# Transformer block: retention, latent attention, merge and MLP, with seven-product matmul steps

A Trainium2 kernel in Tile, and a series of changes to it. Each change is traced through the code, then its result is given.

The kernel runs a whole block on 256 tokens. Weights stream in by DMA into `raw` tiles, ScalarE and VectorE split them into `hi` and `lo` parts, and TensorE multiplies three combinations of those parts into PSUM. Large activations share the six slots of tag `act16`, and the eight PSUM banks are shared by `pmm` and `pat`. Long products are lists of parts: an `Eight` block makes plain products, while a `Seven` block makes seven products from combined forms, whose activation side is kept in sets such as those in `combs`. Tracked reads and writes of tiles order the engines, and `later` delays small pieces of work by a count of parts.

## The inputs

The reference program's inputs, by name, type and shape:

~~~text
x: float32 [1, 256, 2048]
positions: int32 [1, 256]
norm_mix_g: float32 [1, 2048]
w_in: float32 [1, 2048, 11328]
ret_norm_g: float32 [1, 2048]
w_ret_o: float32 [1, 2048, 2048]
q_a_norm_g: float32 [1, 512]
w_q_b: float32 [1, 512, 3072]
kv_a_norm_g: float32 [1, 512]
w_kv_b: float32 [1, 512, 4096]
w_mla_o: float32 [1, 2048, 2048]
w_out: float32 [1, 2048, 2048]
norm_mlp_g: float32 [1, 2048]
w_up: float32 [1, 2048, 8192]
w_down: float32 [1, 8192, 2048]
norm_f_g: float32 [2048]
~~~

## The kernel

This version passes the check below. Parts that the changes do not touch are left out, as marked.

~~~python
import itertools
import math
from contextlib import ExitStack
import numpy as np
import concourse.bass as bass
import concourse.bacc as bacc
import concourse.tile as tile
from concourse import mybir
from concourse._compat import with_exitstack
from concourse.bass_utils import run_bass_kernel_spmd
F32 = mybir.dt.float32
F32R = mybir.dt.float32r
BF16 = mybir.dt.bfloat16
I32 = mybir.dt.int32
AF = mybir.ActivationFunctionType
ALU = mybir.AluOpType
P = 128
S = 256
D = 2048
KT = D // P
LORA = 512
LT = LORA // P
RH = 8
MH = 16
CHUNK = 64
DFF = 8192
FT = DFF // P
SU = 3
SJ = KT // 2
ST = SU * 1024 // P
EARLY, LATE = 6, 2
AHEAD = 4
PAIRED = 6
MAKE = 9, 2 * EARLY + 18
SUMS = (4, 7, 10), (0, 1, 2)
MANUAL = {getattr(mybir.EngineType, n) for n in ('Activation', 'DVE', 'PE', 'SP', 'Pool')}
SSF = 68
DP = FT // 2
KP = KT // 2
XC = 2, 10
EARLIES = 7, 15, 60
SEVEN = {"rg": ((2, 4, 5),), "rv": ((2, 4, 5), (2, 4, 5)), "gr": ((1, 3, 5, 6), (2, 4, 5)), "yr": ((2, 4, 5), (2, 4, 5)), "gm": ((3, 5, 6), (2, 4, 5))}
DS = (3, 6, 8, 11, 13, 16, 18, 20, 22, 24, 26), (3, 5, 7, 9, 11, 13, 15, 17, 19, 21, 23, 25, 27)
FINAL, FORDER, FSETS, HEAD, MAKE0 = (4, 5), (0, 1, 2, 3, 6, 4, 5, 7), 8, 3, 35
WHOLE = (14, 17, 20, 23, 26, 30, 31, 8, 9, 10, 11)
EVERY = 3
FETCH = 3, 6, 10, 13, 16
KEPT = 3
MORE = 3
EPS = 1e-6
QK_SCALE = float(192.0 ** -0.5)
LOWEST = -3.4e38
WARM = 8
MASKED = -3.0e38
MAGIC = 12582912.0
# ... lines 56 to 59 left out
PI_F = 3.1415925
V_MIX, V_RET, V_QA, V_KV, V_MLP, V_INV = 0, 16, 32, 36, 40, 56
N_VEC = 60
FIRSTS = 6
XN = (9, 13)
ANGLES = (0,) * 6 + (2,) * 8 + (0, 0)
FILL = 1, 1, 1, 1, 1, 1, 1, 1
LEAD = S + FIRSTS * P
C_ID, C_MASK = 0, 128
N_CONST = 512
# ... lines 70 to 77 left out
def _rope_cols():
# ... lines 79 to 82 left out
    c[:, 0] = np.tile(inv64, 2)
    c[:, 1] = np.tile(inv32, 4)
# ... lines 85 to 99 left out
def block_kernel(ctx: ExitStack, tc: tile.TileContext, A):
    nc = tc.nc
    V, SC, G, PE = nc.vector, nc.scalar, nc.gpsimd, nc.tensor
    act = ctx.enter_context(tc.tile_pool(name="act", bufs=6))
    wp = ctx.enter_context(tc.tile_pool(name="wp", bufs=3))
    cp = ctx.enter_context(tc.tile_pool(name="cp", bufs=1))
    pmm = ctx.enter_context(tc.tile_pool(name="pmm", bufs=4, space=bass.MemoryType.PSUM))
    pat = ctx.enter_context(tc.tile_pool(name="pat", bufs=4, space=bass.MemoryType.PSUM))
    def big(name, dt=F32, shape=(P, KT, S)):
        return act.tile(list(shape), dt, tag="act16", name=name)
    class Pair:
        def __init__(self, name):
            self.t = [big(f"{name}{i}", F32R, (P, KT // 2, 2, S)) for i in range(2)]
        def both(self, k):
            return self.t[k // 8][:, k % 8].rearrange("p j n -> p (j n)")
        def hi(self, k, sl=slice(None)):
            return self.t[k // 8][:, k % 8, 0, sl]
        def lo(self, k, sl=slice(None)):
            return self.t[k // 8][:, k % 8, 1, sl]
        def span(self, k, n):
            b = self.t[k // 8][:, k % 8 : k % 8 + n]
            return b[:, :, 0], b[:, :, 1]
    class Lora:
        def __init__(self, t):
            self.t = t
        def both(self, k):
            return self.t[:, k].rearrange("p j n -> p (j n)")
        def hi(self, k, sl=slice(None)):
            return self.t[:, k, 0, sl]
        def lo(self, k, sl=slice(None)):
            return self.t[:, k, 1, sl]
    def mmps(name):
        return pmm.tile([P, 512], F32, tag="mm", name=name)
    def atps(name):
        return pat.tile([P, 512], F32, tag="at", name=name)
    uid = [0]
    def wtile(kind, shape):
        uid[0] += 1
        dt, bufs = (F32, 5) if kind == "raw" else (F32R, 4)
        return wp.tile(shape, dt, tag=kind, bufs=bufs, name=f"{kind}{uid[0]}")
# ... lines 140 to 148 left out
    HK = KT // 2
# ... lines 150 to 187 left out
    PRODUCTS = ((3, 0, 0), (4, 0, 1), (2, 1, 0), (5, 1, 1), (6, 2, 0), (1, 2, 1), (7, 3, 0))
    def combine(pair, j, o, pool=None):
        n = o.shape[1]
        if pool:
            x, q = (
                pool.tile([P, n, 2, 2, P], F32, tag=f"mix{i}", bufs=1, name=f"mix{i}{uid[0]}_{j}") for i in range(2)
            )
            q = q.rearrange("p j k t n -> p j (k t) n")
        else:
            x, q = wtile("raw", [P, n, 2, 2, P]), wtile("raw", [P, n, 4, P])
        hi, lo = pair.span(2 * j, 2 * n)
        V.tensor_tensor(
            out=x.rearrange("p j k t n -> p (j k) (t n)"), in0=hi.bitcast(F32), in1=lo.bitcast(F32), op=ALU.add
        )
        a11, a12, a21, a22 = (x[:, :, k, t] for t in range(2) for k in range(2))
        a2, a5, a6, a4 = (q[:, :, f] for f in range(4))
        yield
        V.tensor_tensor(out=a2, in0=a11, in1=a12, op=ALU.subtract)
        V.tensor_tensor(out=a5, in0=a11, in1=a21, op=ALU.subtract)
        yield
        V.tensor_tensor(out=a6, in0=a2, in1=a21, op=ALU.subtract)
        V.tensor_tensor(out=a4, in0=a6, in1=a22, op=ALU.add)
        yield
        split(o[:, :, 0], o[:, :, 1], q)
    class Combos:
        FORM = {2: 0, 5: 1, 6: 2, 4: 3}
        RAW = {1: (1, 0), 3: (0, 1), 7: (1, 1)}
        def __init__(self, name, pair):
            self.name, self.pair, self.t = name, pair, []
# ... lines 217 to 228 left out
    env = {}
    def rings(pool, more, sraw, forms, big=None):
        slot[0] = -1
        env.update(pool=pool, more=more, sraw=sraw, forms=forms, big=big)
    def pair(shape):
# ... lines 234 to 241 left out
        return [
            pool.tile(shape, F32R, tag=f"more{kind}", bufs=more, name=f"more{kind}{uid[0]}_{slot[0]}")
            for kind in ("hi", "lo")
        ]
    class Step:
# ... lines 247 to 249 left out
        def load(self, part):
            if part:
                return
            self.rb = wtile("raw", [P, 2, 512])
            if env["sraw"]:
                self.ra = env["pool"].tile([P, 2, 512], F32, tag="sraw", bufs=2, name=f"sraw{uid[0]}")
            else:
                self.ra = wtile("raw", [P, 2, 512])
            nc.sync.dma_start(self.ra, self.src[:, :2])
            nc.sync.dma_start(self.rb, self.src[:, 2:])
            forms = env["forms"]
            self.fa, self.fb = (forms[:, (2 * self.j + i) % forms.shape[1]] for i in range(2))
        def prep(self, part):
            if part == 0:
                V.tensor_tensor(
                    out=self.fa, in0=self.rb[:, 1:].to_broadcast([P, 2, 512]), in1=self.ra, op=ALU.add
                )
                self.middle()
            r = (self.ra, self.fa, self.fb, self.rb[:, :1])[part]
            hi, lo = pair([P, r.shape[1], 512])
            split(hi, lo, r)
            self.ws[part] = hi, lo
            if part == 0:
                V.tensor_tensor(out=self.fb[:, 0], in0=self.fa[:, 0], in1=self.ra[:, 1], op=ALU.add)
                V.tensor_tensor(out=self.fb[:, 1], in0=self.fb[:, 0], in1=self.rb[:, 0], op=ALU.add)
        def middle(self):
            pass
        def mm(self, part):
            if part == 0 and self.j == 0:
                self.qs.update({f: (mmps if f in (3, 4, 2, 5) else atps)(f"zs{uid[0]}{f}") for f in (3, 4, 2, 5, 6, 1, 7)})
            if part == 1:
                self.between()
            hi, lo = self.ws.pop(part)
            first, last = self.j == 0, self.j == SJ - 1
            for f, i, o in PRODUCTS:
                if i == part:
                    ah, al = self.x.get(f, self.j)
                    q = self.qs[f]
                    PE.matmul(q, ah, hi[:, o], start=first, stop=False)
                    PE.matmul(q, al, hi[:, o], start=False, stop=False)
                    PE.matmul(q, ah, lo[:, o], start=False, stop=last)
            if part == 3 and last:
                self.end()
    ROLE = {(0, 0): 0, (0, 1): 1, (1, 0): 4, (1, 1): 7}
# ... lines 294 to 311 left out
    class Tokens:
        def __init__(self, pair, j, sets):
            self.pair, self.j, self.sets = pair, j, sets
        direct = False
        def load(self):
            pass
# ... lines 318 to 326 left out
    class Eight:
        def __init__(self, banks, src, h, into=None):
            self.banks, self.src, self.h, self.into, self.raw, self.ws = banks, src, h, into, {}, {}
        def load(self, part):
            if part == self.h.direct:
                self.h.load()
            self.raw[part] = wtile("raw", [P, 2, 512])
            nc.sync.dma_start(self.raw[part], self.src[:, 1:3] if part else self.src[:, 0::3])
        def prep(self, part):
            if part == 0:
                self.h.prep()
            if self.into:
                if part == 0:
                    self.over = big(f"over{uid[0]}", F32R, (P, 2, 2, 2, 512))
                hi, lo = self.over[:, part, 0], self.over[:, part, 1]
            else:
                hi, lo = pair([P, 2, 512])
            split(hi, lo, self.raw.pop(part))
            self.ws[part] = hi, lo
# ... lines 346 to 349 left out
        def mm(self, part):
            for t in range(2):
                for c in range(2):
                    self.add(part, t, c)
            self.ws.pop(part)
            self.after(part)
        def after(self, part):
            pass
    class Seven(Step):
# ... lines 359 to 361 left out
        def load(self, part):
            if part == 0:
                self.h.load()
            super().load(part)
        def prep(self, part):
            if part == 0:
                self.h.mix()
                self.h.prep()
            super().prep(part)
        def middle(self):
            self.h.cut()
        def mm(self, part):
            hi, lo = self.ws.pop(part)
            for f, i, o in PRODUCTS:
                if i == part:
                    self.banks.add(f, self.h.get(f), (hi[:, o], lo[:, o]))
            if part == 3 and self.end:
                self.end()
    def partial(banks, tmp):
        q = banks.q
        def tt(o, a, b, op):
            V.tensor_tensor(out=o, in0=a, in1=b, op=op)
# ... lines 384 to 400 left out
    def stream(parts, after):
        loaded = prepped = 0
        for n, (it, h) in enumerate(parts):
# ... lines 404 to 412 left out
            soon(n)
    def product(parts, name, src, x, sets, tmp, at, done, order):
        count = sum(isinstance(p, Seven) for p, h in parts if h == 0)
        for half in range(len(at)):
# ... lines 417 to 460 left out
    def join(out, ps):
        t = rope_pool.tile([P, S], F32, tag="join", bufs=2, name="join")
        SC.copy(t, ps[:, S:])
        V.tensor_tensor(out=out, in0=ps[:, :S], in1=t, op=ALU.add)
    def joined(ps):
        t = rope_pool.tile([P, S], F32, tag="val", bufs=2, name="val")
        join(t, ps)
        return t
    def split(hi, lo, val, scale=None):
        if scale is None:
            SC.copy(hi, val)
            V.tensor_tensor(out=lo, in0=val, in1=hi.bitcast(F32), op=ALU.subtract)
        else:
            SC.activation(hi, val, AF.Copy, scale=scale)
            V.scalar_tensor_tensor(
                lo, in0=val, scalar=scale, in1=hi.bitcast(F32), op0=ALU.mult, op1=ALU.subtract
            )
    ones = cp.tile([P, P], F32, name="ones")
    G.memset(ones, 1.0)
    negh = cp.tile([P, 2], F32, name="negh")
    G.memset(negh, -0.5)
    halfpi = cp.tile([P, 1], F32, name="halfpi")
    G.memset(halfpi, math.pi / 2.0)
    warm = cp.tile([P, 1], F32, name="warm")
    rctx = ExitStack()
    rope_pool = rctx.enter_context(tc.tile_pool(name="rope", bufs=2))
    cold = rope_pool.tile([P, 512], BF16, tag="cold", bufs=1, name="cold")
    V.memset(cold, 0.0)
    xctx = ExitStack()
    xcp = xctx.enter_context(tc.tile_pool(name="xcp", bufs=1))
    xc = xcp.tile([P, 3, 2, 4, P], F32R, name="xc")
    ictx = ExitStack()
    ip = ictx.enter_context(tc.tile_pool(name="ip", bufs=1))
# ... lines 494 to 498 left out
    lead0 = ip.tile([P, N_VEC + LEAD], F32, name="lead0")
    vec0 = lead0[:, :N_VEC]
    x = Pair("x")
    posi = ip.tile([P, S], I32, name="posi")
    xn = ip.tile([P, 2, D], F32, name="xn")
    ssx = ip.tile([P, 2], F32, name="ssx")
    con = cp.tile([P, N_CONST], F32, name="con")
# ... lines 506 to 508 left out
    vec = cp.tile([P, N_VEC], F32, name="vec")
    posf = ip.tile([P, S], F32, name="posf")
    turned = [[ip.tile([P, S], F32, name=f"{n}{j}") for n in ("ang", "kk")] for j in range(2)]
# ... lines 512 to 578 left out
    early = ip.tile([P, FIRSTS, S], F32, name="early")
    for j in range(FIRSTS):
        join(early[:, j], firsts[j])
    rx = cp.tile([P, 2], F32, name="rx")
    rms(rx, ssx, D, 2)
    rr = ip.tile([P, 2, P], F32, name="rr")
# ... lines 585 to 589 left out
    rxb = rope_pool.tile([P, S], F32, tag="rxb", bufs=1, name="rxb")
    V.tensor_copy(rxb, pb[:, :S])
    tabs = []
    def table(j):
        ang, kk = turned[j]
        sgn = vec[:, V_INV + 2 + j : V_INV + 3 + j]
        cos, sin = (
            (ip if j == 0 else rope_pool).tile([P, S], F32, tag=f"{name}{j}", bufs=1, name=f"{name}{j}")
# ... lines 598 to 607 left out
    def rope(out, ps, cos, sin, step):
        n = ps.shape[1]
        tmp = rope_pool.tile([P, n, S], F32, tag="rope", bufs=1, name="rope")
# ... lines 611 to 622 left out
    class Turned:
        def __init__(self, u):
            self.u, self.raw, self.ws = u, {}, {}
        def load(self, part):
            self.raw[part] = wtile("raw", [P, HK, P])
            nc.sync.dma_start(self.raw[part], A["w_rqk"][self.u][:, part * HK : (part + 1) * HK])
        def prep(self, part):
            hi, lo = pair([P, HK, P])
            split(hi, lo, self.raw.pop(part))
            self.ws[part] = hi, lo
        def mm(self, part):
            if part == 0:
                self.ps = atps(f"qk{self.u}")
            w = self.ws.pop(part)
            t_pass1(self.ps, w, x, part * HK, HK, part == 0)
            t_pass2(self.ps, w, x, part * HK, HK, part == 1)
            if part:
                h, i = divmod(self.u, 2)
                if i == 0:
                    vals[h] = rope_pool.tile([P, 2, S], F32, tag="val", bufs=2, name=f"val{h}")
                join(vals[h][:, i], self.ps)
                if i:
                    later.append([1, lambda: rope(qk[:, :, h], vals.pop(h), *tabs[0], 64)])
    vals = {}
    rv = big("rv", shape=(P, 2, D))
    def tokens(out, act):
# ... lines 649 to 652 left out
        return done
    def run(parts, after=lambda n: None):
        with tc.manual_schedule(engines=MANUAL):
            stream(parts, after)
            while later:
                soon(0)
    def room(name, more, sraw, big=None):
        ctx = ExitStack()
        pool = ctx.enter_context(tc.tile_pool(name=name, bufs=1))
        tmp = pool.tile([P, 4, 512], F32, name=f"{name}sums")
        rings(pool, more, sraw, pool.tile([P, 2, 2, 512], F32, name=f"{name}forms"), big)
# ... lines 664 to 674 left out
    def gates(banks, t, c, col):
        if col not in sgs:
            sgs[col] = rp.tile([P, 2, 512], F32, tag="sg", bufs=2, name=f"sg{col}")
# ... lines 678 to 682 left out
    def after(n):
        nonlocal making, rp, lpool
        if n == heads_at:
            ictx.close()
            lpool = lp.enter_context(tc.tile_pool(name="lp", bufs=1))
            rp = rctx2.enter_context(tc.tile_pool(name="rp", bufs=1))
        if n in XC:
            i = 2 * XC.index(n)
            making = combine(x, i, xc[:, i : min(i + 2, 3)], ip)
        next(making, None)
        if n in EARLIES:
            h = EARLIES.index(n)
            rope(qk[:, :, h], early[:, 2 * h : 2 * h + 2], *tabs[0], 64)
# ... lines 696 to 706 left out
    kpe = rope_pool.tile([P, S], F32, tag="kpe", bufs=1, name="kpe")
    def lora_norm(s, parts):
        n = len(parts) // 2
        cn = lpool.tile([P, 2, LORA], F32, name="cn1") if s else None
        cn = [
            cn[:, t] if s else rope_pool.tile([P, LORA], F32, tag="val", bufs=2, name=f"cn0{t}") for t in range(2)
        ]
        ss = lpool.tile([P, 2, 32], F32, name=f"ss{s}")[:, :, :n]
# ... lines 715 to 719 left out
        r = lpool.tile([P, 64], F32, name=f"rc{s}")[:, :2]
# ... lines 721 to 744 left out
    def compress():
# ... lines 746 to 754 left out
        cns["kn"] = lpool.tile([P, 2, 2, 64], F32, name="kn")
# ... lines 756 to 781 left out
    if True:
        preps, sds, ons = {}, {}, {}
        def ret_gates():
            for g in range(2, RH // 2):
# ... lines 786 to 792 left out
                sgs[g] = rp.tile([P, 2, 512], F32, tag="sg", bufs=2, name=f"sg{g}")
# ... lines 794 to 796 left out
        def ret_prep(h):
            q, k = qk[:, 0, h], qk[:, 1, h]
            qs = rp.tile([P, 2, S], F32R, tag="qs", bufs=2, name=f"qs{h}")
            ks = rp.tile([P, 2, P], F32R, tag="ks", bufs=2, name=f"ks{h}")
            vs = rp.tile([P, 2, 2, S], F32R, tag="vs", bufs=2, name=f"vs{h}")
# ... lines 802 to 804 left out
            dec = rp.tile([P, 256], F32, tag="dec", bufs=2, name=f"dec{h}")
            nc.sync.dma_start(dec, A["dec"][:, h])
            preps[h] = qs, ks, vs, dec
        def ret_scores(h):
# ... lines 809 to 813 left out
            sd = rp.tile([P, 384], F32, tag="sd", bufs=2, name=f"sd{h}")
            V.tensor_tensor(out=sd[:, :S], in0=pS[:, :S], in1=dec, op=ALU.mult)
            V.tensor_tensor(out=sd[:, S:], in0=pS[:, S:384], in1=dec[:, :P], op=ALU.mult)
            sp = rp.tile([P, 2, 384], F32R, tag="sp", bufs=2, name=f"sp{h}")
            split(sp[:, 0], sp[:, 1], sd)
            sds[h] = sp
        def ret_values(h):
# ... lines 821 to 828 left out
            on = rp.tile([P, 2, S], F32, tag="on", bufs=3, name=f"on{h}")
            mv = rp.tile([P, 2, 2], F32, tag="mv", bufs=2, name=f"mv{h}")
            rs = rp.tile([P, 2], F32, tag="rs", bufs=2, name=f"rsd{h}")
            for t in range(2):
                st = rp.tile([P, 6], F32, tag="st", bufs=2, name=f"st{h}{t}")
# ... lines 834 to 837 left out
            nb = rp.tile([P, 2], F32, tag="nb", bufs=2, name=f"nb{h}")
# ... lines 839 to 881 left out
    yc = kp.tile([P, max(map(len, SEVEN["yr"])), 2, 4, P], F32R, name="yc")
    xd = kp.tile([P, 1, 2, 4, P], F32R, name="xd")
# ... lines 884 to 895 left out
    def after(n):
        nonlocal gm, cc, turning
        if n == 1:
            cns[0] = lora_norm(0, [(t, 0, pcq[t]) for t in range(2)])
        elif n == gm_at:
            cc = big("cc", F32R, shape=(P, 2 * LT, 2, S))
            gm = big("gm", shape=(P, 2, D))
            turning = itertools.chain(lora_turn(1, cns[1]), lora_turn(0, cns[0]))
        if n >= gm_at + 1:
            next(turning, None)
# ... lines 906 to 916 left out
    with ExitStack() as mctx:
        mp = mctx.enter_context(tc.tile_pool(name="mp", bufs=1))
# ... lines 919 to 923 left out
        kfull = mp.tile([P, 2, P], F32, name="kfull")
# ... lines 925 to 935 left out
        def mla_scores(h):
# ... lines 937 to 945 left out
            pr = mp.tile([P, 384], F32, tag="pr", bufs=3, name=f"pr{h}")
            mx = mp.tile([P, 32], F32, tag="mx", bufs=4, name=f"mx{h}")[:, :4]
            parts = (slice(0, P), slice(P, 384))
            for j, sl in enumerate(parts):
                V.tensor_tensor_reduce(
                    pr[:, sl], pS[:, sl], mask[:, sl], QK_SCALE, LOWEST, ALU.add, ALU.max, mx[:, j : j + 1]
                )
            V.tensor_scalar(mx[:, :2], mx[:, :2], -1.0, None, op0=ALU.mult)
            for j, sl in enumerate(parts):
                SC.activation(
                    pr[:, sl], pr[:, sl], AF.Exp, bias=mx[:, j : j + 1],
                    accum_out=mx[:, 2 + j : 3 + j],
                )
            V.reciprocal(mx[:, 2:], mx[:, 2:])
            for j, sl in enumerate(parts):
                SC.activation(pr[:, sl], pr[:, sl], AF.Copy, scale=mx[:, 2 + j : 3 + j])
            probs[h] = pr
        def mla_turn(h):
# ... lines 964 to 967 left out
            pt = mp.tile([P, P], F32, tag="pt", bufs=2, name=f"pt{h}")
            SC.copy(pt, pT[:, S:384])
            pp = mp.tile([P, 2, S], F32R, tag="pp", bufs=2, name=f"pp{h}")
            split(pp[:, 0], pp[:, 1], pT[:, :S])
            probs[h] = pt, pp
        def mla_values(h):
            pt, pp = probs.pop(h)
            vs, v1 = heads[h // 4, "v"]
            if h % 2 == 0:
                outs[h // 2] = atps(f"my{h}")
            pm = outs[h // 2]
            o = (h % 2) * S
            es = slice(h % 4 * P, (h % 4 + 1) * P)
            mm3(pm[:, o : o + S], (vs[:, 0, es], vs[:, 1, es]), (pp[:, 0], pp[:, 1]))
            PE.matmul(pm[:, o + P : o + S], v1[:, es], pt, start=False, stop=True, skip_group_check=True)
            if h % 2 == 1:
                pv = outs.pop(h // 2).rearrange("p (j n) -> p j n", j=2)
                split(*my.span(h - 1, 2), pv)
        cq, ckv = Lora(cc[:, :LT]), Lora(cc[:, LT:])
        mg = Pair("mg")
        def mla_projections(g):
            j0 = 2 * (g % 2)
            raw = rope_pool.tile([P, 2, S], F32, tag="val", bufs=2, name=f"raw{g}")
            for i, ps in lora_pair(A["w_qpe"][g // 2, :, j0 : j0 + 2], cq, g == 0):
                join(raw[:, i], ps)
                if i:
                    pe = mp.tile([P, 2, S], F32, tag="pe", bufs=2, name=f"pe{g}")
                    rope(pe, raw, *tabs[1], 32)
                    pes = vkp[:, 5 + g % 2].rearrange("p (i j n) -> p i j n", i=2, j=2)
                    for j, b in enumerate(sides):
                        SC.copy(pes[b, :, j], pe[b, :, P:])
                        V.tensor_tensor(
                            out=pes[sides[1 - j], :, j],
                            in0=pe[b, :, P:],
                            in1=pes[b, :, j].bitcast(F32),
                            op=ALU.subtract,
                        )
                    for n in range(2):
                        heads[2 * g + n, "pe"] = pe[:, n], pes[:, n]
                yield
            for jj in range(2):
                js = slice(2 * jj, 2 * jj + 2)
                qh = []
                for i, ps in lora_pair(A["w_qn"][g, :, js], cq, g == jj == 0):
                    h = 4 * g + 2 * jj + i
                    q0 = mp.tile([P, S], F32, tag="q0", bufs=6, name=f"q0{h}")
                    qs = mp.tile([P, 2, P], F32R, tag="qs", bufs=6, name=f"qs{h}")
                    join(q0, ps)
                    split(qs[:, 0], qs[:, 1], q0[:, P:])
                    qh.append((q0[:, :P], qs))
                    yield
                for i, ps in lora_pair(A["w_kn"][g, :, js], ckv, g == jj == 0):
                    h = 4 * g + 2 * jj + i
                    k0 = mp.tile([P, S], F32, tag="k0", bufs=6, name=f"k0{h}")
                    ks = mp.tile([P, 2, S], F32R, tag="ks", bufs=6, name=f"ks{h}")
                    join(k0, ps)
                    split(ks[:, 0], ks[:, 1], k0)
                    heads[h] = (*qh[i], k0[:, :P], ks)
                    yield
            pss = [mmps(f"v{g}{t}") for t in range(2)]
            for kh in range(2):
                n_unit(pss, A["w_v"][g, :, 2 * kh : 2 * kh + 2], ckv, 2 * kh, 2, kh == 0, kh == 1)
                yield
            vs = vkp[:, 2 * (g % 2) : 2 * (g % 2) + 2]
            split(vs[:, 0], vs[:, 1], pss[0])
            v1 = mp.tile([P, 512], F32, tag="v1", bufs=2, name=f"v1{g}")
            SC.copy(v1, pss[1])
            heads[g, "v"] = vs, v1
        mob = [Banks("mo", half, KP, n) for half, n in enumerate((0, 3))]
        def mla_out_begin():
            rings(None, 0, False, None)
            for j in range(6):
                d = Eight(mob[0], A["w_mla_o"][0, j], Tokens(my, j, None))
                for part in range(2):
                    d.load(part)
                    d.prep(part)
                    d.mm(part)
                    yield
        SLOTS = (
            ((0, 2, 4, 6), (4, 6, 8, 10), (6, 8, 10, 12)),
            ((0, 1, 2, 3), (4, 5, 7, 8), (6, 7, 9, 10)),
        )
        def mla_attention(g):
            plan = {}
            slots = SLOTS[g == 3]
            for fn, when in zip((mla_scores, mla_turn, mla_values), slots):
                for i in range(4):
                    plan.setdefault(when[i], []).append((fn, 4 * g + i))
            for slot in range(max(plan) + 1):
                for fn, h in plan.get(slot, ()):
                    fn(h)
                yield
        def interleave(a, b):
            for _ in a:
                next(b, None)
            for _ in b:
                pass
        for g in range(4):
            interleave(mla_projections(g), mla_attention(g - 1) if g else iter(()))
        interleave(mla_out_begin(), mla_attention(3))
    rctx.close()
    hn = big("hn", shape=(P, 2, D))
    hT = Pair("hT")
    def transposed(name, x, kt, ps):
        pT = ps(name)
        for j in range(2):
            for t in range(2):
                o = j * S + t * P
                PE.transpose(pT[:, o : o + P], x[:, t, (kt + j) * P : (kt + j + 1) * P], ident)
        return pT
    def mlp_turn(c, jj, d, ps=atps):
        kt = 4 * c + 2 * jj
        pT = transposed(f"ht{c}{jj}", hn, kt, ps)
        def cut():
            for j in range(2):
                g = vec[:, V_MLP + kt + j : V_MLP + kt + j + 1]
                split(hT.hi(kt + j), hT.lo(kt + j), pT[:, j * S : (j + 1) * S], scale=g)
        later.append([d, cut])
    def merge_turn(c, jj, ps):
        kt = 4 * c + 2 * jj
        pT = transposed(f"mt{c}{jj}", gm, kt, ps)
        later.append([1, lambda: split(*mg.span(kt, 2), pT.rearrange("p (j n) -> p j n", j=2))])
    zp = ctx.enter_context(tc.tile_pool(name="zp", bufs=1))
    hidd = ctx.enter_context(tc.tile_pool(name="hidd", bufs=1, space=bass.MemoryType.DRAM))
    hc = Combos("hc", hT)
    ssh = cp.tile([P, 2, 4], F32, name="ssh")
    rh2 = cp.tile([P, 2], F32, name="rh2")
    wctx = ExitStack()
    mw = wctx.enter_context(tc.tile_pool(name="mw", bufs=1))
    wsums = mw.tile([P, 4, 512], F32, name="wsums")
    wforms = mw.tile([P, 2, 2, 512], F32, name="wforms")
    wsets = mw.tile([P, 3, 2, 4, P], F32R, name="wsets")
    parts, plan, makings = [], {}, []
    def at(n, fn):
        plan.setdefault(n, []).append(fn)
    def merged(banks, t, c):
        o = (2 * banks.half + c) * 512
        cs = slice(o, o + 512)
# ... lines 1106 to 1112 left out
    def entry(c, t):
        return hn[:, t, c * 512 : (c + 1) * 512]
    def summed(c, t, ps):
        h = entry(c, t)
        V.tensor_tensor(out=h, in0=ps, in1=h, op=ALU.add)
        later.append([0, lambda: SC.activation(ps, h, AF.Square, accum_out=ssh[:, t, c : c + 1])])
    class Chunk:
        def __init__(self, c, m, outs):
            self.c, self.m, self.outs = c, m, outs
        def load(self, part):
            self.raw = wtile("raw", [P, 2, 512])
            k = self.m % 2 * 2
            nc.sync.dma_start(self.raw, A["w_out"][4 * self.c + self.m // 2][:, k : k + 2])
        def prep(self, part):
            self.w = pair([P, 2, 512])
            split(*self.w, self.raw)
        def mm(self, part):
            c, m, outs = self.c, self.m, self.outs
            if m == 0:
                outs.extend(atps(f"wo{c}{t}") for t in range(2))
            for t in range(2):
                n_tile(outs[t], self.w, mg, t, 2 * m, 2, m == 0, m == 7)
            if m == 7:
                later.extend([t * (c == 0), lambda t=t: summed(c, t, outs[t])] for t in range(2))
    def over(banks):
        def fn(part):
            if part:
                for i, (t, c) in enumerate(((0, 0), (1, 0), (0, 1), (1, 1))):
                    later.append([i, lambda t=t, c=c: merged(banks, t, c)])
        return fn
    def in_pairs(banks, src, x, seq, used, then, over):
        count, steps = sum(k == 7 for k, _ in seq), 0
        for k, j in seq:
            h = Tokens(x, j, used)
            if k == 7:
                steps += 1
                def end():
                    sums = partial(banks, wsums)
                    later.extend([d, lambda: next(sums)] for d in range(2))
                    then()
                it = Seven(banks, src[j], h, steps - 1, end if steps == count else None)
                parts.extend((it, part) for part in range(4))
            else:
                it = Eight(banks, src[j], h)
                parts.extend((it, part) for part in range(2))
        if over:
            it.after = over
    def mo_half(half, seq):
        used = [wsets[:, i] for i in range(3)]
        in_pairs(mob[half], A["w_mla_o"][half], my, seq, used, lambda: None, over(mob[half]))
    mo_half(0, ((8, 6), (8, 7)))
    at(0, lambda: makings.append(combine(my, 0, wsets[:, :2])))
    at(3, lambda: makings.append(combine(my, 2, wsets[:, 2:])))
    base = len(parts)
    mo_half(1, ((8, 3), (8, 4), (8, 5), (8, 6), (7, 0), (7, 1), (7, 2), (8, 7)))
    for i in range(4):
        at(base + 3 + i, lambda i=i: merge_turn(i // 2, i % 2, mmps))
    base = len(parts)
    def chunks(c):
        outs = []
        parts.extend((Chunk(c, m, outs), 0) for m in range(8))
    def turned_at(n, c, d, ps=atps):
        for jj in range(2):
            at(n + jj, lambda jj=jj: mlp_turn(c, jj, d, ps))
    wob = Banks("wo", 0, KP, len(FINAL))
    def raised():
        def fn(t):
            for c in range(2):
                h, r = entry(2 + c, t), wob.rest[t, c]
                V.tensor_tensor(out=h, in0=h, in1=r, op=ALU.add)
        later.extend([2 + t, lambda t=t: fn(t)] for t in range(2))
    def ended(part):
        if part:
            for i, (c, t) in enumerate(((0, 0), (0, 1), (1, 0), (1, 1))):
                later.append([i, lambda t=t, c=c: summed(2 + c, t, wob.q[ROLE[t, c]])])
    seq = [(7 if j in FINAL else 8, j) for j in FORDER]
    used = {j: wsets[:, i] for i, j in enumerate(FINAL)}
    def final(seq, then):
        return in_pairs(wob, A["w_out_s"], mg, seq, used, raised, then)
    final(seq[:HEAD], None)
    mid = len(parts)
    chunks(0)
    final(seq[HEAD:], ended)
    at(base + 1, lambda: nc.sync.dma_start(hn, A["x"].rearrange("(t p) d -> p t d", p=P)))
    for i in range(4):
        at(base + 3 + i, lambda i=i: merge_turn(2 + i // 2, i % 2, atps))
    at(base + FSETS, lambda: makings.append(combine(mg, FINAL[0], wsets[:, :2])))
    for jj in range(2):
        at(mid + 9, lambda jj=jj: mlp_turn(0, jj, jj + 1))
    at(base + MAKE0, lambda: makings.append(hc.make(0)))
    last = len(parts)
    chunks(1)
    turned_at(last + 3, 2, 1)
    turned_at(last + 4, 3, 1)
    off = len(parts)
    turned_at(off, 1, 0)
    at(off + 2, lambda: makings.append(hc.make(1)))
# ... lines 1210 to 1215 left out
    hid = [
        hidd.tile([P, 2, S], F32, name=f"hid{i}") if i in WHOLE else hidd.tile([P, 2, 2, S], F32, name=f"hid{i}")
# ... lines 1218 to 1220 left out
    def store(pair, t):
# ... lines 1222 to 1224 left out
        d = zd.tile([P, 2, 2, S], F32R, tag="hd", bufs=3, name=f"hd{pair}")
# ... lines 1226 to 1230 left out
    def held(name):
        return zp.tile([P, 2, S], F32, tag="hs", bufs=5, name=name)
# ... lines 1233 to 1238 left out
    class Unit:
        def __init__(self, i, order, between=None):
            self.i, self.order, self.between, self.raw, self.ws = i, order, between, {}, {}
        def load(self, part):
            self.raw[part] = wtile("raw", [P, HK, P])
            k = (part ^ self.order) * HK
            nc.sync.dma_start(self.raw[part], A["w_up"][self.i][:, k : k + HK])
        def prep(self, part):
            hi, lo = pair([P, HK, P])
            split(hi, lo, self.raw.pop(part))
            self.ws[part] = hi, lo
        def mm(self, part):
            if part == 0:
                self.ps = (mmps if self.i < 4 else atps)(f"z{self.i}")
            w = self.ws.pop(part)
            k = (part ^ self.order) * HK
            t_pass1(self.ps, w, hT, k, HK, part == 0)
            t_pass2(self.ps, w, hT, k, HK, part == 1)
            if part:
                self.evict()
            if self.between:
                self.between(part)
# ... lines 1261 to 1310 left out
    for u in range(SU):
        qs = {}
        for j in range(SJ):
            st = step(u, j, qs)
            for h in range(4):
                parts.append((st, h))
                if (u, j, h) in use:
                    un = Unit(units.pop(0), 0)
                    parts += [(un, 0), (un, 1)]
    assert not units
    for n, i in enumerate(range(FT - ST - LATE, FT - ST)):
        un = Unit(i, 0, drain(((0, 1), (1, 2))[n]))
        parts += [(un, 0), (un, 1)]
    down = len(parts)
    combs, sets = {}, {}
    ssf = cp.tile([P, 2, SSF], F32, name="ssf")
    rf = cp.tile([P, 2], F32, name="rf")
    class Hidden:
        def __init__(self, j):
            self.j = j
            self.direct = j not in WHOLE
        def load(self):
            if self.direct:
                self.t = hp.tile([P, 2, 2, S], F32R, tag="dd", bufs=5, name=f"dd{uid[0]}")
                nc.sync.dma_start(self.t.bitcast(F32), hid[self.j])
            else:
                self.raw = held(f"hl{uid[0]}")
                nc.sync.dma_start(self.raw, hid[self.j])
        def prep(self):
            if not self.direct:
                self.t = hp.tile([P, 2, 2, S], F32R, tag="ds", bufs=2, name=f"ds{uid[0]}")
                split(self.t[:, 0], self.t[:, 1], self.raw)
        def mix(self):
            self.q = None
            if self.j not in sets:
                if self.direct:
                    self.raw = held(f"hl{uid[0]}")
                    V.tensor_tensor(
                        out=self.raw, in0=self.t[:, 0].bitcast(F32), in1=self.t[:, 1].bitcast(F32), op=ALU.add
                    )
                n = len(sets) % len(WHOLE)
                if len(sets) < len(WHOLE) and n % 4 == 0:
                    combs[n // 4] = big(f"comb{n // 4}", F32R, (P, 4, 2, 4, P))
                sets[self.j] = combs[n // 4][:, n % 4]
                self.q = q = held(f"dq{uid[0]}").rearrange("p k (t n) -> p (k t) n", t=2)
                r = self.raw.rearrange("p k (t n) -> p (k t) n", t=2)
                V.tensor_tensor(
                    out=q[:, :2], in0=r[:, :1].to_broadcast([P, 2, P]), in1=r[:, 1:3], op=ALU.subtract
                )
                V.tensor_tensor(out=q[:, 2], in0=q[:, 1], in1=r[:, 1], op=ALU.subtract)
                V.tensor_tensor(out=q[:, 3], in0=q[:, 2], in1=r[:, 3], op=ALU.add)
        def cut(self):
            if self.q is not None:
                split(sets[self.j][:, 0], sets[self.j][:, 1], self.q)
        def block(self, k, t):
            ts = slice(t * P, (t + 1) * P)
            return self.t[:, 0, k, ts], self.t[:, 1, k, ts]
        def get(self, f):
            if f in Combos.RAW:
                return self.block(*Combos.RAW[f])
            i = {5: 0, 2: 1, 6: 2, 4: 3}[f]
            c = sets[self.j]
            return c[:, 0, i], c[:, 1, i]
    class Kept(Eight):
        def mm(self, part):
            pass
        def narrow(self, t, c):
            last = mmps("dnlast")
            for q, cs in ((self.banks.q[ROLE[t, c]], slice(0, 256)), (last, slice(256, 512))):
                own = q is last
                for part, (hi, lo) in self.ws.items():
                    i = c if part else 1 - c
                    ah, al = self.h.block(part, t)
                    q = q[:, :256]
                    PE.matmul(q, ah, hi[:, i, cs], start=own and part == 0, stop=False)
                    PE.matmul(q, ah, lo[:, i, cs], start=False, stop=False)
                    PE.matmul(q, al, hi[:, i, cs], start=False, stop=part == 1)
# ... lines 1388 to 1391 left out
    def fold(half, t, c, p):
        h = residual(half, t, c)
        V.scalar_tensor_tensor(h, in0=p, scalar=rh2[:, t : t + 1], in1=h, op0=ALU.mult, op1=ALU.add)
# ... lines 1395 to 1402 left out
    def scale(t, c):
        h = residual(0, t, c)
        V.tensor_tensor(out=h, in0=h, in1=gt[:, 0, c * 512 : (c + 1) * 512], op=ALU.mult)
    def placed(seven, at):
        s, n = list(seven), [j for j in (*range(ST // 2, DP), *range(ST // 2)) if j not in seven]
        return [(s if m in at else n).pop(0) for m in range(DP)]
    def sums(t, n):
        r = rf[:, t : t + 1]
        if n == 2:
# ... lines 1412 to 1417 left out
    def normalize(t, lo, hi, eng=nc.sync):
        r = rf[:, t : t + 1]
        o = hn2[:, t, lo:hi]
        if lo < 1024:
            SC.activation(o, o, AF.Copy, scale=r)
        else:
            V.scalar_tensor_tensor(o, in0=o, scalar=r, in1=gt[:, 0, lo:hi], op0=ALU.mult, op1=ALU.mult)
        eng.dma_start(A["out"][t * P : (t + 1) * P, lo:hi], o)
    both = [Banks("dn", half, DP, len(at)) for half, at in enumerate(DS)]
    extra = [j for j in range(DP) if j not in WHOLE][: len(DS[1]) - len(WHOLE)]
    again = list(WHOLE)
    for i, j in enumerate(extra):
        again.insert(EVERY * (i + 1) - 1, j)
    orders = placed(WHOLE, DS[0]), placed(again, DS[1])
    hooks, kept, count = {}, [], 0
    for half, banks in enumerate(both):
        at = DS[half]
        def end(banks=banks):
            sums = partial(banks, gt[:, 1].rearrange("p (i n) -> p i n", i=4))
            def spread(t):
                for c in range(2):
                    fold(banks.half, t, c, banks.rest[t, c])
            later.extend([2 * d + 1, lambda: next(sums)] for d in range(2))
            later.extend([2 * d + 5, lambda d=d: spread(d)] for d in range(2))
        for m, j in enumerate(orders[half]):
            if half == 0 and m in FETCH:
                hooks[len(parts)] = FETCH.index(m)
            elif half and m == 1:
                hooks[len(parts)] = len(FETCH)
            if m in at:
                st = Seven(banks, A["w_down"][half, j], Hidden(j), count, end if m == max(at) else None)
                parts += [(st, h) for h in range(4)]
                count += 1
            elif half and m >= DP - KEPT:
                kept.append(Kept(banks, A["w_down"][half, j], Hidden(j), m != DP - 2))
                parts += [(kept[-1], h) for h in range(2)]
            else:
                d = Eight(banks, A["w_down"][half, j], Hidden(j))
                parts += [(d, h) for h in range(2)]
    def after(n):
        nonlocal zo, keep, hn2, gt, hp, zd
        for fn in plan.pop(n, ()):
            fn()
        if makings and (n < off + 2 * EARLY or n % 2 == 0):
            if next(makings[0], makings) is makings:
                makings.pop(0)
        if n == off - 1:
            wctx.close()
            zd = zctx.enter_context(tc.tile_pool(name="zd", bufs=1))
            env["forms"] = big("forms", shape=(P, 4, 2, 512))
        if n == down - 8:
            zctx.close()
            hp = ctx.enter_context(tc.tile_pool(name="hp", bufs=1))
        if n == off + 3:
            keep = hidd.tile([P, 2, D], F32, name="hnkeep")
            SC.dma_start(keep, hn)
            zo = big("zo", shape=(P, 2, 4, 512))
        elif n - off in MAKE:
            makings.append(hc.make(2 + MAKE.index(n - off)))
        at = hooks.get(n, -1)
        if at == 0:
            hn2 = big("hn2", shape=(P, 2, D))
            gt = big("gt", shape=(P, 2, D))
        if 0 <= at < 4:
            t, part = at % 2, slice(at // 2 * 1024, at // 2 * 1024 + 1024)
            nc.sync.dma_start(hn2[:, t, part], keep[:, t, part])
        elif at == 4:
            nc.sync.dma_start(gt[:, 0], A["norm_f_g"].partition_broadcast(P))
        elif at == len(FETCH):
            for t in range(2):
                for c in range(2):
                    def one(t=t, c=c):
                        later.append([1, finish(0, t, c, c)])
                    later.append([2 * t + c, one])
                    later.append([6 + 2 * t + c, lambda t=t, c=c: scale(t, c)])
    zo = keep = hn2 = gt = hp = zd = None
    rings(zp, MORE, True, wforms)
# ... lines 1495 to 1538 left out
def _cols(v):
    return np.asarray(v).reshape(-1, P).T
def kernel(x, positions, norm_mix_g, w_in, ret_norm_g, w_ret_o, q_a_norm_g, w_q_b,
# ... lines 1542 to 1585 left out
    A = {
        n: nc.dram_tensor(n, a.shape, mybir.dt.from_np(a.dtype), kind="ExternalInput").ap()
        for n, a in ins.items()
    }
    A["out"] = nc.dram_tensor("out", (S, D), F32, kind="ExternalOutput").ap()
# ... lines 1591 to 1595 left out
~~~

## The check

Each version is built for the chip and then run in the instruction-level simulator with its race detector on. The run must end, and the outputs must be finite and agree with the reference within bounds. A version can fail by a data race (a PSUM bank conflict among them), a semaphore race, a deadlock, NaN or inf, wrong values, a read of memory that it has not written, or a refusal by the build. The simulator fills memory that was never written with NaN and refuses most reads of bytes that still belong to an earlier tile. Tile gives a tile its slot at its first write; tiles of one tag take their slots in the order in which the code first writes them, while other ready work may be reordered; a deadlock over slots is found when the kernel is built.

## Change 1, to the kernel above

~~~diff
--- before.py
+++ after.py
@@ -40,10 +40,12 @@
 XC = 2, 10
 EARLIES = 7, 15, 60
 SEVEN = {"rg": ((2, 4, 5),), "rv": ((2, 4, 5), (2, 4, 5)), "gr": ((1, 3, 5, 6), (2, 4, 5)), "yr": ((2, 4, 5), (2, 4, 5)), "gm": ((3, 5, 6), (2, 4, 5))}
-DS = (3, 6, 8, 11, 13, 16, 18, 20, 22, 24, 26), (3, 5, 7, 9, 11, 13, 15, 17, 19, 21, 23, 25, 27)
+DS = (3, 6, 8, 11, 13, 16, 18, 20, 22, 24, 26), (3, 5, 7, 9, 11, 13, 15, 17, 19, 21, 23, 25, 27, 28)
+MADE, MERGE, MORDER = 5, 1, ((8, 4), (8, 5), (7, 0), (8, 6), (7, 1), (7, 2), (7, 3), (8, 7))
 FINAL, FORDER, FSETS, HEAD, MAKE0 = (4, 5), (0, 1, 2, 3, 6, 4, 5, 7), 8, 3, 35
 WHOLE = (14, 17, 20, 23, 26, 30, 31, 8, 9, 10, 11)
-EVERY = 3
+BORDER = (29,)
+ENDS = ((1, 5), (3, 7)), ((0, 2), (1, 3))
 FETCH = 3, 6, 10, 13, 16
 KEPT = 3
 MORE = 3
@@ -984,7 +986,6 @@
                 pv = outs.pop(h // 2).rearrange("p (j n) -> p j n", j=2)
                 split(*my.span(h - 1, 2), pv)
         cq, ckv = Lora(cc[:, :LT]), Lora(cc[:, LT:])
-        mg = Pair("mg")
         def mla_projections(g):
             j0 = 2 * (g % 2)
             raw = rope_pool.tile([P, 2, S], F32, tag="val", bufs=2, name=f"raw{g}")
@@ -1033,16 +1034,22 @@
             v1 = mp.tile([P, 512], F32, tag="v1", bufs=2, name=f"v1{g}")
             SC.copy(v1, pss[1])
             heads[g, "v"] = vs, v1
-        mob = [Banks("mo", half, KP, n) for half, n in enumerate((0, 3))]
+        msets = big("msets", F32R, (P, 4, 2, 4, P))
+        mob = [Banks("mo", half, KP, n) for half, n in enumerate((0, 4))]
         def mla_out_begin():
             rings(None, 0, False, None)
+            todo = itertools.chain(*(combine(my, 2 * i, msets[:, 2 * i : 2 * i + 2]) for i in range(2)))
             for j in range(6):
                 d = Eight(mob[0], A["w_mla_o"][0, j], Tokens(my, j, None))
                 for part in range(2):
                     d.load(part)
                     d.prep(part)
                     d.mm(part)
+                    if 2 * j + part >= MADE:
+                        next(todo, None)
                     yield
+            for _ in todo:
+                pass
         SLOTS = (
             ((0, 2, 4, 6), (4, 6, 8, 10), (6, 8, 10, 12)),
             ((0, 1, 2, 3), (4, 5, 7, 8), (6, 7, 9, 10)),
@@ -1066,6 +1073,7 @@
             interleave(mla_projections(g), mla_attention(g - 1) if g else iter(()))
         interleave(mla_out_begin(), mla_attention(3))
     rctx.close()
+    mg = Pair("mg")
     hn = big("hn", shape=(P, 2, D))
     hT = Pair("hT")
     def transposed(name, x, kt, ps):
@@ -1096,7 +1104,7 @@
     mw = wctx.enter_context(tc.tile_pool(name="mw", bufs=1))
     wsums = mw.tile([P, 4, 512], F32, name="wsums")
     wforms = mw.tile([P, 2, 2, 512], F32, name="wforms")
-    wsets = mw.tile([P, 3, 2, 4, P], F32R, name="wsets")
+    wsets = mw.tile([P, 2, 2, 4, P], F32R, name="wsets")
     parts, plan, makings = [], {}, []
     def at(n, fn):
         plan.setdefault(n, []).append(fn)
@@ -1158,15 +1166,13 @@
         if over:
             it.after = over
     def mo_half(half, seq):
-        used = [wsets[:, i] for i in range(3)]
+        used = [msets[:, i] for i in range(4)]
         in_pairs(mob[half], A["w_mla_o"][half], my, seq, used, lambda: None, over(mob[half]))
     mo_half(0, ((8, 6), (8, 7)))
-    at(0, lambda: makings.append(combine(my, 0, wsets[:, :2])))
-    at(3, lambda: makings.append(combine(my, 2, wsets[:, 2:])))
     base = len(parts)
-    mo_half(1, ((8, 3), (8, 4), (8, 5), (8, 6), (7, 0), (7, 1), (7, 2), (8, 7)))
+    mo_half(1, MORDER)
     for i in range(4):
-        at(base + 3 + i, lambda i=i: merge_turn(i // 2, i % 2, mmps))
+        at(base + MERGE + i, lambda i=i: merge_turn(i // 2, i % 2, mmps))
     base = len(parts)
     def chunks(c):
         outs = []
@@ -1348,8 +1354,8 @@
                     V.tensor_tensor(
                         out=self.raw, in0=self.t[:, 0].bitcast(F32), in1=self.t[:, 1].bitcast(F32), op=ALU.add
                     )
-                n = len(sets) % len(WHOLE)
-                if len(sets) < len(WHOLE) and n % 4 == 0:
+                n = len(sets) % 12
+                if len(sets) < 12 and n % 4 == 0:
                     combs[n // 4] = big(f"comb{n // 4}", F32R, (P, 4, 2, 4, P))
                 sets[self.j] = combs[n // 4][:, n % 4]
                 self.q = q = held(f"dq{uid[0]}").rearrange("p k (t n) -> p (k t) n", t=2)
@@ -1371,6 +1377,13 @@
             i = {5: 0, 2: 1, 6: 2, 4: 3}[f]
             c = sets[self.j]
             return c[:, 0, i], c[:, 1, i]
+    class Sets(Eight):
+        def prep(self, part):
+            super().prep(part)
+            if part == 0:
+                self.h.mix()
+            else:
+                self.h.cut()
     class Kept(Eight):
         def mm(self, part):
             pass
@@ -1424,11 +1437,12 @@
             V.scalar_tensor_tensor(o, in0=o, scalar=r, in1=gt[:, 0, lo:hi], op0=ALU.mult, op1=ALU.mult)
         eng.dma_start(A["out"][t * P : (t + 1) * P, lo:hi], o)
     both = [Banks("dn", half, DP, len(at)) for half, at in enumerate(DS)]
-    extra = [j for j in range(DP) if j not in WHOLE][: len(DS[1]) - len(WHOLE)]
-    again = list(WHOLE)
-    for i, j in enumerate(extra):
-        again.insert(EVERY * (i + 1) - 1, j)
-    orders = placed(WHOLE, DS[0]), placed(again, DS[1])
+    first = placed(WHOLE, DS[0])
+    extra = [first[m] for m in BORDER]
+    again = [*WHOLE, *extra]
+    for i, j in enumerate([j for j in first if j not in again][: len(DS[1]) - len(again)]):
+        again.insert(3 * i + 2, j)
+    orders = first, placed(again, DS[1])
     hooks, kept, count = {}, [], 0
     for half, banks in enumerate(both):
         at = DS[half]
@@ -1437,8 +1451,9 @@
             def spread(t):
                 for c in range(2):
                     fold(banks.half, t, c, banks.rest[t, c])
-            later.extend([2 * d + 1, lambda: next(sums)] for d in range(2))
-            later.extend([2 * d + 5, lambda d=d: spread(d)] for d in range(2))
+            for (n, m), d in zip(ENDS[banks.half], range(2)):
+                later.append([n, lambda: next(sums)])
+                later.append([m, lambda d=d: spread(d)])
         for m, j in enumerate(orders[half]):
             if half == 0 and m in FETCH:
                 hooks[len(parts)] = FETCH.index(m)
@@ -1452,7 +1467,7 @@
                 kept.append(Kept(banks, A["w_down"][half, j], Hidden(j), m != DP - 2))
                 parts += [(kept[-1], h) for h in range(2)]
             else:
-                d = Eight(banks, A["w_down"][half, j], Hidden(j))
+                d = (Eight if half or m not in BORDER else Sets)(banks, A["w_down"][half, j], Hidden(j))
                 parts += [(d, h) for h in range(2)]
     def after(n):
         nonlocal zo, keep, hn2, gt, hp, zd
~~~

The change builds four `my` sets in `msets` during `mla_out_begin`, moves `mg` after `rctx.close()`, prepares block `first[29]`'s set early through `Sets`, and gives the last half fourteen `Seven` steps. Two things are to be checked: whether `msets` and `mg` find `act16` slots at their first writes, and whether each `combs` slot reused modulo 12 has had its old set's last read.

`combine` yields three times before its `split`, and `mla_out_begin` calls `next(todo, None)` from part `MADE` = 5 on, so `msets` is first written at part 8. `cc` is read through `cq` and `ckv` in `mla_projections`, and `mla_projections(3)` has run out before `mla_out_begin` starts. Its slot needs nothing behind `msets`. Moving `mg = Pair("mg")` moves no write. When `merge_turn` first writes `mg.t[0]`, `my`'s two tiles, `msets`, `gm` and `m1` still have readers, five of six slots. `mg.t[1]` starts at `kt` 8, after `mo_half(1, MORDER)` has ended the reads of `my` and `msets`.

`WHOLE` fills n 0 to 10, and `first[29]`, block 5, takes n 11. `again` is 14, 17, 12, 20, 23, 13, then the rest. Block 12 takes n 0 at position 7; block 14 read it at position 3. Block 13 takes n 1 at position 13; block 17 read it at position 5. Five parts separate block 14's last set read from block 12's `prep`. The kernel above, which passes, has the same gap: its modulo of 11 gives block 0, at position 7, block 14's place. Block 13's gap is longer, so each read is traced before the overwrite.

Verdict: it passes the check.

Result: the version passed the check.

## Change 2, on top of change 1

~~~diff
--- before.py
+++ after.py
@@ -1354,8 +1354,8 @@
                     V.tensor_tensor(
                         out=self.raw, in0=self.t[:, 0].bitcast(F32), in1=self.t[:, 1].bitcast(F32), op=ALU.add
                     )
-                n = len(sets) % 12
-                if len(sets) < 12 and n % 4 == 0:
+                n = len(sets)
+                if n % 4 == 0:
                     combs[n // 4] = big(f"comb{n // 4}", F32R, (P, 4, 2, 4, P))
                 sets[self.j] = combs[n // 4][:, n % 4]
                 self.q = q = held(f"dq{uid[0]}").rearrange("p k (t n) -> p (k t) n", t=2)
~~~

The change drops the modulo on `len(sets)`, so the thirteenth and fourteenth sets go to a new `comb3` tile rather than into places of `combs[0]`. Two things are to be checked: whether `sets[self.j]` indexes an existing `combs` entry for every block, and whether an `act16` slot can come free for `comb3` without waiting on work queued behind its first write.

`len(sets)` runs from 0 to 13 as blocks are added, and `combs[n // 4]` is created at n 0, 4, 8 and 12. Block 5, through `Sets`, takes n 11; block 12 takes n 12 in the new `comb3`, and block 13 takes n 13 there. Every index names an existing entry.

`act` has `bufs=6`. When block 12 at second-half position 7 first writes `comb3`, the slots hold `comb0`, `comb1`, `comb2`, `forms`, `hn2` and `gt`. `forms` serves every `Seven` up to position 28, and `hn2` and `gt` serve `normalize`. `comb2` is read by block 5 at 28, and `comb1` by block 8 at 21. `comb0`, first to be done, holds the sets of 14, 17, 20 and 23, and block 23 reads its set at position 11.

So `comb3` waits for block 23's products. Those add to the same half-1 sums as block 12's and stand behind them on TensorE, whose matmuls start and complete in program order by the Trainium skill's TensorE page. Block 12's product 4 reads `comb3`. Each waits for the other, with six of six slots held.

Verdict: it deadlocks.

Result: the version deadlocked.

~~~text
DeadlockException: Deadlock detected!
Tile comb3_13350 (needed by I-13356, InstTensorCopy from kernel.py::473) is waiting for a slot of tag 'act16' of pool 'act' (bufs=6); all of that tag's slots are held by comb0_11704, comb1_12177, comb2_12590, forms_8267, gt_11801, hn2_11800.
Tile raw1388_13484 (needed by I-13485, InstDMACopy from kernel.py::336) is waiting for a slot of tag 'raw' of pool 'wp' (bufs=5); all of that tag's slots are held by raw1369_13324, raw1376_13377, raw1379_13397, raw1380_13417, raw1385_13464.
If the tiles on a line above must be live at the same time, raise bufs= for their tag or give some of them another tag.
  line 1606, in kernel: with tile.TileContext(nc, schedule_with_timeline_sim=True) as tc:
~~~

## Change 3, to the kernel above

This one passes the check and is taken as given; some later changes start from it.

~~~diff
--- before.py
+++ after.py
@@ -41,6 +41,7 @@
 EARLIES = 7, 15, 60
 SEVEN = {"rg": ((2, 4, 5),), "rv": ((2, 4, 5), (2, 4, 5)), "gr": ((1, 3, 5, 6), (2, 4, 5)), "yr": ((2, 4, 5), (2, 4, 5)), "gm": ((3, 5, 6), (2, 4, 5))}
 DS = (3, 6, 8, 11, 13, 16, 18, 20, 22, 24, 26), (3, 5, 7, 9, 11, 13, 15, 17, 19, 21, 23, 25, 27)
+MADE, MERGE, MORDER = 5, 1, ((8, 4), (8, 5), (7, 0), (8, 6), (7, 1), (7, 2), (7, 3), (8, 7))
 FINAL, FORDER, FSETS, HEAD, MAKE0 = (4, 5), (0, 1, 2, 3, 6, 4, 5, 7), 8, 3, 35
 WHOLE = (14, 17, 20, 23, 26, 30, 31, 8, 9, 10, 11)
 EVERY = 3
@@ -984,7 +985,6 @@
                 pv = outs.pop(h // 2).rearrange("p (j n) -> p j n", j=2)
                 split(*my.span(h - 1, 2), pv)
         cq, ckv = Lora(cc[:, :LT]), Lora(cc[:, LT:])
-        mg = Pair("mg")
         def mla_projections(g):
             j0 = 2 * (g % 2)
             raw = rope_pool.tile([P, 2, S], F32, tag="val", bufs=2, name=f"raw{g}")
@@ -1033,16 +1033,22 @@
             v1 = mp.tile([P, 512], F32, tag="v1", bufs=2, name=f"v1{g}")
             SC.copy(v1, pss[1])
             heads[g, "v"] = vs, v1
-        mob = [Banks("mo", half, KP, n) for half, n in enumerate((0, 3))]
+        msets = big("msets", F32R, (P, 4, 2, 4, P))
+        mob = [Banks("mo", half, KP, n) for half, n in enumerate((0, 4))]
         def mla_out_begin():
             rings(None, 0, False, None)
+            todo = itertools.chain(*(combine(my, 2 * i, msets[:, 2 * i : 2 * i + 2]) for i in range(2)))
             for j in range(6):
                 d = Eight(mob[0], A["w_mla_o"][0, j], Tokens(my, j, None))
                 for part in range(2):
                     d.load(part)
                     d.prep(part)
                     d.mm(part)
+                    if 2 * j + part >= MADE:
+                        next(todo, None)
                     yield
+            for _ in todo:
+                pass
         SLOTS = (
             ((0, 2, 4, 6), (4, 6, 8, 10), (6, 8, 10, 12)),
             ((0, 1, 2, 3), (4, 5, 7, 8), (6, 7, 9, 10)),
@@ -1066,6 +1072,7 @@
             interleave(mla_projections(g), mla_attention(g - 1) if g else iter(()))
         interleave(mla_out_begin(), mla_attention(3))
     rctx.close()
+    mg = Pair("mg")
     hn = big("hn", shape=(P, 2, D))
     hT = Pair("hT")
     def transposed(name, x, kt, ps):
@@ -1096,7 +1103,7 @@
     mw = wctx.enter_context(tc.tile_pool(name="mw", bufs=1))
     wsums = mw.tile([P, 4, 512], F32, name="wsums")
     wforms = mw.tile([P, 2, 2, 512], F32, name="wforms")
-    wsets = mw.tile([P, 3, 2, 4, P], F32R, name="wsets")
+    wsets = mw.tile([P, 2, 2, 4, P], F32R, name="wsets")
     parts, plan, makings = [], {}, []
     def at(n, fn):
         plan.setdefault(n, []).append(fn)
@@ -1158,15 +1165,13 @@
         if over:
             it.after = over
     def mo_half(half, seq):
-        used = [wsets[:, i] for i in range(3)]
+        used = [msets[:, i] for i in range(4)]
         in_pairs(mob[half], A["w_mla_o"][half], my, seq, used, lambda: None, over(mob[half]))
     mo_half(0, ((8, 6), (8, 7)))
-    at(0, lambda: makings.append(combine(my, 0, wsets[:, :2])))
-    at(3, lambda: makings.append(combine(my, 2, wsets[:, 2:])))
     base = len(parts)
-    mo_half(1, ((8, 3), (8, 4), (8, 5), (8, 6), (7, 0), (7, 1), (7, 2), (8, 7)))
+    mo_half(1, MORDER)
     for i in range(4):
-        at(base + 3 + i, lambda i=i: merge_turn(i // 2, i % 2, mmps))
+        at(base + MERGE + i, lambda i=i: merge_turn(i // 2, i % 2, mmps))
     base = len(parts)
     def chunks(c):
         outs = []
~~~

## Change 4, on top of change 1

This one passes the check and is taken as given; a later change starts from it.

~~~diff
--- before.py
+++ after.py
@@ -40,12 +40,12 @@
 XC = 2, 10
 EARLIES = 7, 15, 60
 SEVEN = {"rg": ((2, 4, 5),), "rv": ((2, 4, 5), (2, 4, 5)), "gr": ((1, 3, 5, 6), (2, 4, 5)), "yr": ((2, 4, 5), (2, 4, 5)), "gm": ((3, 5, 6), (2, 4, 5))}
-DS = (3, 6, 8, 11, 13, 16, 18, 20, 22, 24, 26), (3, 5, 7, 9, 11, 13, 15, 17, 19, 21, 23, 25, 27, 28)
+DS = (3, 6, 8, 11, 13, 16, 18, 20, 22, 24, 26), (3, 5, 7, 9, 11, 13, 15, 17, 19, 21, 23, 25, 27)
 MADE, MERGE, MORDER = 5, 1, ((8, 4), (8, 5), (7, 0), (8, 6), (7, 1), (7, 2), (7, 3), (8, 7))
 FINAL, FORDER, FSETS, HEAD, MAKE0 = (4, 5), (0, 1, 2, 3, 6, 4, 5, 7), 8, 3, 35
 WHOLE = (14, 17, 20, 23, 26, 30, 31, 8, 9, 10, 11)
 BORDER = (29,)
-ENDS = ((1, 5), (3, 7)), ((0, 2), (1, 3))
+ENDS = ((1, 5), (3, 7)), ((1, 5), (3, 7))
 FETCH = 3, 6, 10, 13, 16
 KEPT = 3
 MORE = 3
~~~

## Change 5, on top of change 3

~~~diff
--- before.py
+++ after.py
@@ -40,7 +40,7 @@
 XC = 2, 10
 EARLIES = 7, 15, 60
 SEVEN = {"rg": ((2, 4, 5),), "rv": ((2, 4, 5), (2, 4, 5)), "gr": ((1, 3, 5, 6), (2, 4, 5)), "yr": ((2, 4, 5), (2, 4, 5)), "gm": ((3, 5, 6), (2, 4, 5))}
-DS = (3, 6, 8, 11, 13, 16, 18, 20, 22, 24, 26), (3, 5, 7, 9, 11, 13, 15, 17, 19, 21, 23, 25, 27)
+DS = (3, 6, 8, 11, 13, 16, 18, 20, 22, 24, 27), (3, 5, 7, 9, 11, 13, 15, 17, 19, 21, 23, 25, 27)
 MADE, MERGE, MORDER = 5, 1, ((8, 4), (8, 5), (7, 0), (8, 6), (7, 1), (7, 2), (7, 3), (8, 7))
 FINAL, FORDER, FSETS, HEAD, MAKE0 = (4, 5), (0, 1, 2, 3, 6, 4, 5, 7), 8, 3, 35
 WHOLE = (14, 17, 20, 23, 26, 30, 31, 8, 9, 10, 11)
@@ -985,6 +985,7 @@
                 pv = outs.pop(h // 2).rearrange("p (j n) -> p j n", j=2)
                 split(*my.span(h - 1, 2), pv)
         cq, ckv = Lora(cc[:, :LT]), Lora(cc[:, LT:])
+        mg = Pair("mg")
         def mla_projections(g):
             j0 = 2 * (g % 2)
             raw = rope_pool.tile([P, 2, S], F32, tag="val", bufs=2, name=f"raw{g}")
@@ -1072,7 +1073,6 @@
             interleave(mla_projections(g), mla_attention(g - 1) if g else iter(()))
         interleave(mla_out_begin(), mla_attention(3))
     rctx.close()
-    mg = Pair("mg")
     hn = big("hn", shape=(P, 2, D))
     hT = Pair("hT")
     def transposed(name, x, kt, ps):
~~~

The change moves the first half's last `Seven` step from position 26 to 27 and the `mg` tile calls back before `mla_projections`. Two things are to be checked: whether the delayed `partial` and `spread` calls of half 0 complete before half 1 needs their banks and results, and whether `mg` still takes its `act16` slots at first write in a workable order.

`end` of half 0 runs in part 3 of the step now at position 27; call that part p. Positions 28 to 31 are `Eight` blocks of two parts each, p+1 to p+8, and half 1 begins at p+9. The counts queued are 1 and 3 for `next(sums)`, then 5 and 7 for `spread`. `partial` has therefore read its product banks by p+3, and both `fold` rounds on `banks.rest` come by p+7, inside half 0. The hook for half 1 stands at its position 1, p+11, and only there are `one`, which runs `finish`, and `scale`, with counts of six or more, queued. The results are in the residual before either touches it.

`mg = Pair("mg")` makes tile() calls only, and a slot is given at the first write. That write is still the `split` into `mg.span(kt, 2)` queued by `merge_turn`, after `msets` and before `hn`. At that time `my.t[0]`, `my.t[1]`, `msets`, `gm` and `m1` still have readers, five of six `act16` slots. `mg.t[1]` is first written at `kt` 8, after `mo_half(1, MORDER)`, where `my` and `msets` are last read.

Verdict: it passes the check.

Result: the version passed the check.

## Change 6, on top of change 4

~~~diff
--- before.py
+++ after.py
@@ -44,7 +44,7 @@
 MADE, MERGE, MORDER = 5, 1, ((8, 4), (8, 5), (7, 0), (8, 6), (7, 1), (7, 2), (7, 3), (8, 7))
 FINAL, FORDER, FSETS, HEAD, MAKE0 = (4, 5), (0, 1, 2, 3, 6, 4, 5, 7), 8, 3, 35
 WHOLE = (14, 17, 20, 23, 26, 30, 31, 8, 9, 10, 11)
-BORDER = (29,)
+BORDER = (29, 30)
 ENDS = ((1, 5), (3, 7)), ((1, 5), (3, 7))
 FETCH = 3, 6, 10, 13, 16
 KEPT = 3
~~~

The change adds position 30 to `BORDER`, so two first-half blocks build sets through `Sets`, and the thirteen second-half `Seven` steps take no further blocks. Two things are to be checked: whether the thirteenth set, placed by `len(sets) % 12`, lands in a `combs` entry with no reads left, and whether the `hs` ring serves two adjacent `Sets` blocks.

`first[29]` and `first[30]` are blocks 5 and 6, so `again` is `WHOLE` followed by 5 and 6, thirteen blocks for thirteen positions, and nothing is inserted. In the first half `WHOLE` fills n 0 to 10, with block 14 at n 0. `Sets` at position 29 finds `len(sets)` 11 and puts block 5 in `combs[2][:, 3]`. `Sets` at position 30 finds 12; 12 % 12 is 0, so block 6's `cut` writes `combs[0][:, 0]`.

That entry still has reads to come. The second half's first `Seven`, at position 3, is block 14. It is still a key of `sets`, so `mix` leaves `self.q` as None and `cut` does nothing. `get` hands `mm` the entry `combs[0][:, 0]`, now block 6's, for products 2, 4, 5 and 6.

The `hs` ring has five tiles, and each `Sets` block uses two, `hl` and `dq`, both read by the end of its `prep(1)`, so two adjacent blocks fit. The write itself is ordered and legal, but block 14's weights meet block 6's activations, and half 1's sums come out wrong.

Verdict: it gives wrong values.

Result: the version gave wrong values.

~~~text
output 0 (1, 256, 2048): relative error 1.836e-01 (under 2e-2 is asked for); farthest at (0, 30, 1705): -12.58586311340332 for -48.8966178894043
~~~

## Change 7, on top of change 3

~~~diff
--- before.py
+++ after.py
@@ -41,7 +41,7 @@
 EARLIES = 7, 15, 60
 SEVEN = {"rg": ((2, 4, 5),), "rv": ((2, 4, 5), (2, 4, 5)), "gr": ((1, 3, 5, 6), (2, 4, 5)), "yr": ((2, 4, 5), (2, 4, 5)), "gm": ((3, 5, 6), (2, 4, 5))}
 DS = (3, 6, 8, 11, 13, 16, 18, 20, 22, 24, 26), (3, 5, 7, 9, 11, 13, 15, 17, 19, 21, 23, 25, 27)
-MADE, MERGE, MORDER = 5, 1, ((8, 4), (8, 5), (7, 0), (8, 6), (7, 1), (7, 2), (7, 3), (8, 7))
+MADE, MERGE, MORDER = 2, 3, ((8, 4), (8, 5), (7, 0), (8, 6), (7, 1), (7, 2), (7, 3), (8, 7))
 FINAL, FORDER, FSETS, HEAD, MAKE0 = (4, 5), (0, 1, 2, 3, 6, 4, 5, 7), 8, 3, 35
 WHOLE = (14, 17, 20, 23, 26, 30, 31, 8, 9, 10, 11)
 EVERY = 3
@@ -985,6 +985,7 @@
                 pv = outs.pop(h // 2).rearrange("p (j n) -> p j n", j=2)
                 split(*my.span(h - 1, 2), pv)
         cq, ckv = Lora(cc[:, :LT]), Lora(cc[:, LT:])
+        mg = Pair("mg")
         def mla_projections(g):
             j0 = 2 * (g % 2)
             raw = rope_pool.tile([P, 2, S], F32, tag="val", bufs=2, name=f"raw{g}")
~~~

The change sets `MADE` to 2 and `MERGE` to 3, and adds a `Pair("mg")` before `mla_projections` while the later one stays and rebinds the name. Two things are to be checked: whether the first, never-written `mg` tiles leave the `act16` ring unaffected, and whether each later `merge_turn` can get an `mmps` bank beside those that `mob[1]`'s `Seven` steps hold open.

The first `Pair("mg")` makes two tile() calls. `merge_turn` looks `mg` up when its queued lambda runs, after the second `mg = Pair("mg")`, so nothing writes the first pair, and a tile without a write takes no `act16` slot.

`mo_half(0, ...)` gives four parts, so `base` is 4 and the turns fall at parts 7, 8, 9 and 10. `MORDER` puts two `Eight` blocks at parts 4 to 7 and the first `Seven` at 8 to 11. `Eight` uses sums 0, 1, 4 and 7 of `ROLE`; `Seven` adds 3 in its part 0, 2 and 5 in part 1, and 6 in part 2, which is part 10. Then eight sums are open, and `pmm` and `pat` have 4 + 4 banks, so all four `mm` slots are held.

`merge_turn(1, 1, mmps)`, hooked after part 10, needs a fifth. A slot comes free only through `partial`, queued by `end` in part 3 of `(7, 3)`, part 25. `MANUAL` keeps PE in code order, so those matmuls stand behind the waiting transposes. The transposes wait for `partial`, `partial` for part 25, and part 25 for the transposes.

Verdict: it deadlocks.

Result: the version deadlocked.

~~~text
DeadlockException: Deadlock detected!
Tile raw800_7444 (needed by I-7445, InstDMACopy from kernel.py::335) is waiting for a slot of tag 'raw' of pool 'wp' (bufs=5); all of that tag's slots are held by raw779_7249, raw784_7320, raw789_7379, raw796_7423, raw799_7435.
Tile mt11_7304 (needed by I-7305, InstMatmult from kernel.py::1084) is waiting for a slot of tag 'mm' of pool 'pmm' (bufs=4); all of that tag's slots are held by mo12_7275, mo13_7257, mo15_7279, mo16_7297.
If the tiles on a line above must be live at the same time, raise bufs= for their tag or give some of them another tag.
  line 1597, in kernel: with tile.TileContext(nc, schedule_with_timeline_sim=True) as tc:
~~~
